# A change to a kernel

A Trainium2 kernel in Tile. Each change is traced through the code before it is run; then its result is given, and at the end why.

## The inputs

From the reference program:

~~~python
D_MODEL = 1024
BATCH = 1
SEQ = 1024
DEPTH = 1
DEC_BATCH = 8
DEC_SEQ = 1
PAST_LEN = 8192
PAGE_SIZE = 128
D_SSD = D_MODEL
SSD_HEADDIM = 64
H_SSD = D_SSD // SSD_HEADDIM
SSD_GROUPS = 2
SSD_STATE = 128
CONV_K = 4
CONV_DIM = D_SSD + 2 * SSD_GROUPS * SSD_STATE
SSD_CHUNK = 128
D_RWKV = D_MODEL
HD_RWKV = 64
H_RWKV = D_RWKV // HD_RWKV
W_RANK = 64
A_RANK = 64
G_RANK = 128
RWKV_PROJ = 3 * D_RWKV + W_RANK + A_RANK + G_RANK
RWKV_LN_EPS = 64e-5
D_IN = D_SSD + CONV_DIM + H_SSD + RWKV_PROJ + 2 * D_MODEL
N_MEM = 256
MEM_HEADS = 4
MEM_HD = D_MODEL // MEM_HEADS
N_KEYS = 128
N_EXPERTS = N_KEYS * N_KEYS
PEER_HEADS = 8
PEER_DKEY = 256
PEER_HALF = PEER_DKEY // 2
PEER_TOPK = 16
PEER_BLOCK = 128
NORM_EPS = 1e-6
kernel_name = 'hybrid_ssd_rwkv7_peer_decode_step'
~~~

The reference program's inputs, by name, type and shape:

~~~text
x_prompt: float32 [1, 1024, 1024]
x_sample: float32 [8, 1, 1024]
mem_prompt: float32 [1, 256, 1024]
state_ssm: float32 [1, 8, 16, 64, 128]
state_conv: float32 [1, 8, 3, 1536]
state_wkv: float32 [1, 8, 16, 64, 64]
state_shift: float32 [1, 8, 3328]
cache_mem_k: float32 [1, 8, 256, 4, 256]
cache_mem_v: float32 [1, 8, 256, 4, 256]
norm_mix_w: float32 [1, 1024]
w_in: float32 [1, 1024, 7952]
conv_w: float32 [1, 4, 1536]
conv_b: float32 [1, 1536]
dt_bias: float32 [1, 16]
a_log: float32 [1, 16]
d_skip: float32 [1, 16]
ssd_norm_w: float32 [1, 1024]
rwkv_mu: float32 [1, 3328]
rwkv_w0: float32 [1, 1024]
rwkv_w2: float32 [1, 64, 1024]
rwkv_a0: float32 [1, 1024]
rwkv_a2: float32 [1, 64, 1024]
rwkv_g2: float32 [1, 128, 1024]
rwkv_k_k: float32 [1, 1024]
rwkv_k_a: float32 [1, 1024]
rwkv_r_k: float32 [1, 16, 64]
rwkv_ln_w: float32 [1, 1024]
rwkv_ln_b: float32 [1, 1024]
w_out: float32 [1, 1024, 1024]
norm_mem_w: float32 [1, 1024]
mem_norm_w: float32 [1, 1024]
w_mk: float32 [1, 1024, 1024]
w_mv: float32 [1, 1024, 1024]
w_mq: float32 [1, 1024, 1024]
w_mo: float32 [1, 1024, 1024]
norm_ffn_w: float32 [1, 1024]
w_pq: float32 [1, 1024, 2048]
sub_keys: float32 [1, 8, 2, 128, 128]
expert_u: float32 [1, 16384, 1024]
expert_v: float32 [1, 16384, 1024]
norm_final_w: float32 [1024]
~~~

## The kernel

This version passes the check below. Parts that the changes do not touch are left out, as marked.

~~~python
import math
from contextlib import ExitStack
import concourse.bass as bass
from concourse import mybir
from concourse._compat import with_exitstack
F32 = mybir.dt.float32
F32R = mybir.dt.float32r
I32 = mybir.dt.int32
U32 = mybir.dt.uint32
BF = mybir.dt.bfloat16
AF = mybir.ActivationFunctionType
OP = mybir.AluOpType
AX = mybir.AxisListType
P = 128
D = 1024
NS = 8
GROUPS = ((0, 2), (2, 2), (4, 2), (6, 2))
TMAX = 256
Z0, XBC0, DT0, RW0, GS0, GR0 = 0, 1024, 2560, 2576, 5904, 6928
EC = math.exp(-0.5)
NCAND = 50
ROWS = ((0, 1, 16), (1, 1, 8), (2, 1, 5), (3, 1, 4), (4, 1, 3), (5, 3, 2), (8, 8, 1))
NQ3, NG4, NXA, NK1, NU, NUT, NVS, NW, NAC = 26, 6, 2, 5, 7, 9, 6, 5, 1
NQ3B, NSC = 5, 3
ORDER = 0
SATT = (0, 3)
MPOS = 2
SPLIT = (0,)
LATE_SLOTS = ((), tuple(range(64, 128)))
LEAD = 3
ACT_A = range(0, 32, 2)
SPLIT_V = 3
PB = 16
GATHERED = ((0, 1), (0,), ())
def ap4(a, offset, dims):
    return bass.AP(tensor=a.tensor, offset=a.offset + offset, ap=dims)
@with_exitstack
def decode_layer(ctx, tc, I, O):
    nc = tc.nc
    kept = ctx.enter_context(tc.tile_pool(name="kept", bufs=1))
    we = ctx.enter_context(tc.tile_pool(name="we", bufs=1))
    fronts = ctx.enter_context(ExitStack())
    rows_of = fronts.enter_context(tc.tile_pool(name="rows_of", bufs=1))
    const = fronts.enter_context(tc.tile_pool(name="const", bufs=1))
    wk = fronts.enter_context(tc.tile_pool(name="wk", bufs=1))
    psp = ctx.enter_context(tc.tile_pool(name="psp", bufs=1, space=bass.MemoryType.PSUM))
    dr = ctx.enter_context(tc.tile_pool(name="dr", bufs=1, space=bass.MemoryType.DRAM))
    V, S, G, T = nc.vector, nc.scalar, nc.gpsimd, nc.tensor
    load = nc.sync.dma_start
    uid = [0]
    of_experts = {"xa", "acc", "ssm", "act", "cf", "idx", "gate", "dg", "dgs", "six", "sgt", "sact", "ssf"}
    pools = {tag: rows_of for tag in ("U", "q3b", "sc", "gsum")}
    def t(tag, shape, bufs, dt=F32):
        uid[0] += 1
        return (we if tag in of_experts else pools.get(tag, pools.get("wd", wk))).tile(shape, dt, tag=tag, name=f"{tag}_{uid[0]}", bufs=bufs)
    def n_u():
        return NUT if "wd" in pools else NU
    def rowt():
        return t("U", [P, D], n_u())
    def q3():
        return t("q3", [P, 2, TMAX], NQ3)
    def q3b():
        return t("q3b", [P, 2, TMAX], NQ3B)
    def qw():
        return t("qw", [P, 2, TMAX + NS], 4)
    def g4():
        return t("g4", [P, D], NG4)
    def k1():
        return t("k1", [P, 256], NK1)
    def f2():
        return t("f2", [P, 512], 4)
    def pst(tag, bufs):
        uid[0] += 1
        return psp.tile([P, 512], F32, tag=tag, name=f"{tag}_{uid[0]}", bufs=bufs)
    def pp():
        return pst("pp", 2)
    def tp():
        return pst("tp", 1)
    def pg():
        return pst("pg", 1)
    def pc():
        return pst("pc", 2)
    def pv():
        uid[0] += 1
        return psp.tile([P, D], F32, tag="pv", name=f"pv_{uid[0]}", bufs=1)
    def mm(out, a, b, first=True, last=True):
        T.matmul(out, a, b, start=first, stop=last)
    def copy(out, in_, scale=None, bias=None):
        if bias is not None:
            S.activation(out, in_, AF.Identity, scale=scale if scale is not None else 1.0, bias=bias)
        else:
            S.activation(out, in_, AF.Copy, scale=scale if scale is not None else 1.0)
    def gtt(out, a, b, op):
        G.tensor_tensor(out, a, b, op=op)
    ident = kept.tile([P, P], F32, name="ident")
# ... lines 96 to 98 left out
    ones = kept.tile([P, P], F32, name="ones")
    G.memset(ones, 1.0)
    triu = const.tile([P, P], F32, name="triu")
    G.affine_select(out=triu, in_=ones, compare_op=OP.is_ge, fill=0.0, base=0,
                    pattern=[[1, P]], channel_multiplier=-1)
    maskg = const.tile([P, 2, 64], F32, name="maskg")
# ... lines 105 to 110 left out
    rmask = const.tile([P, TMAX // 64, 64], F32, name="rmask")
    G.memset(rmask, 1.0)
    G.memset(rmask[:, :, 0:1], 0.0)
    sel4 = const.tile([P, 2, 32], F32, name="sel4")
# ... lines 115 to 118 left out
    sel4t = const.tile([P, 2, P], F32, name="sel4t")
# ... lines 120 to 124 left out
    blk8 = kept.tile([P, NS], F32, name="blk8")
# ... lines 126 to 129 left out
    iota = kept.tile([P, P], F32, name="iota")
    G.iota(iota, pattern=[[1, P]], base=0, channel_multiplier=0, allow_small_or_imprecise_dtypes=True)
    niota = kept.tile([P, P], F32, name="niota")
    copy(niota, iota, scale=-1.0)
    iota50 = iota[:, :NCAND]
    eps = kept.tile([P, 4], F32, name="eps")
    for i, e in enumerate((1e-6, 16e-6, 64e-5, 0.0)):
        G.memset(eps[:, i:i + 1], e)
    halfc = const.tile([P, 1], F32, name="halfc")
    G.memset(halfc, -0.5 * EC)
    rows = g4()
    at, spots = 0, {}
# ... lines 142 to 151 left out
    cols = const.tile([P, at + at2], F32, name="cols")
# ... lines 153 to 157 left out
    def col(name, i, n=1):
        return cols[:, spots[name] + i:spots[name] + i + n]
# ... lines 160 to 165 left out
    ka1 = const.tile([P, 8], F32, name="ka1")
    V.tensor_scalar(ka1, col("rwkv_k_a", 0, 8), -1.0, 1.0, op0=OP.mult, op1=OP.add)
    omu = const.tile([P, 26], F32, name="omu")
    V.tensor_scalar(omu, col("rwkv_mu", 0, 26), -1.0, 1.0, op0=OP.mult, op1=OP.add)
    def rowb(dst, name, off, n, parts=P):
        load(dst, ap4(I[name], off, [[0, parts], [1, n]]))
    dtb = const.tile([P, 16], F32, name="dtb")
    rowb(dtb, "dt_bias", 0, 16)
    alog = const.tile([P, 16], F32, name="alog")
# ... lines 175 to 177 left out
    dsk = const.tile([P, 16], F32, name="dsk")
    rowb(dsk, "d_skip", 0, 16)
    finw = kept.tile([8, P], F32, name="finw")
    load(finw, ap4(I["norm_final_w"], 0, [[P, 8], [1, P]]))
    wdt = const.tile([P, 8, 16], F32, name="wdt")
    w_in = I["w_in"][0]
    load(wdt, w_in[:, DT0:DT0 + 16].rearrange("(k p) c -> p k c", p=P))
    st = const.tile([P, D], F32, name="st")
    G.memset(st, 0.0)
    rst = const.tile([P, 8, 64], F32, name="rst")
    G.memset(rst, 0.0)
    TT = [const.tile([P, 8, 64], F32, name=f"TT_{i}") for i in range(2)]
# ... lines 190 to 192 left out
    halo = const.tile([P, 12, 3], F32, name="halo")
    G.memset(halo, 0.0)
    shl = const.tile([P, 26], F32, name="shl")
    G.memset(shl, 0.0)
    x2_d = dr.tile([SEQ_ALL, D], F32, name="x2_d")
    xb_d = dr.tile([SEQ_ALL, D], F32, name="xb_d")
    kt_d = dr.tile([2, P, 4, 256], F32, name="kt_d")
    v_d = dr.tile([2, P, D], F32, name="v_d")
    nd_d = [dr.tile([TMAX // 2, 32, 32], F32, name=f"nd_{i}") for i in range(2)]
    td_d = [dr.tile([TMAX // 2, 32, 32], F32, name=f"td_{i}") for i in range(2)]
    def rstd(ss, n, w, scale, e):
        S.activation(ss[:n, :w], ss[:n, :w], AF.Sqrt, scale=scale, bias=eps[:n, e:e + 1])
        V.reciprocal(ss[:n, :w], ss[:n, :w])
    def sumsq(x, n, ss, j=None):
        j = f2().bitcast(BF) if j is None else j
        S.activation(j[:n, :], x, AF.Square, accum_out=ss)
    def weights(w, c0, n=256, split=False):
        x = Weights()
        for i in range(2):
            load(x.half[i][:, :, :n], w[i * 512:(i + 1) * 512, c0:c0 + n].rearrange("(k p) c -> p k c", p=P))
        return parts(x) if split else x
    def wtile(dt=F32):
        return t("w", [P, 4, 256], NW, dt)
    class Weights:
        def __init__(self):
            self.half = [wtile() for _ in range(2)]
        def of(self, k, s):
            return self.half[k // 4][:, k % 4, s]
    class Parts:
        def __init__(self, n):
            self.hi = [t("qw", [P, 2, TMAX + NS], 4, F32R) for _ in range(4)]
            self.lo = [t(tag, [P, D], bufs, F32R)[:, :3 * n].rearrange("p (k x) -> p k x", k=3)
                       for tag, bufs in (("U", n_u()), ("U", n_u()), ("xa", NXA))]
        def of(self, k, s):
            return self.hi[k // 2][:, k % 2, s], self.lo[k // 3][:, k % 3, s]
    def parts(wt):
        def row():
            return t("U", [P, D], n_u(), F32R).rearrange("p (k x) -> p k x", k=4)
        hi, lo = [], []
        for i, w in enumerate(wt.half):
            hi.append(row())
            copy(hi[i], w)
            lo.append(row() if i else wtile(F32R))
            V.tensor_tensor(lo[i], w, hi[i].bitcast(F32), op=OP.subtract)
        return [tuple(x[k // 4][:, k % 4, :] for x in (hi, lo)) for k in range(8)]
    def three(out, a, b, first, last):
        for i, (x, y) in enumerate(((a[0], b[0]), (a[0], b[1]), (a[1], b[0]))):
            mm(out, x, y, first and i == 0, last and i == 2)
    def to_cols(x, n, dst, t0, wname=None):
        for hf in range(2):
# ... lines 243 to 262 left out
    def by_channel(wt, j, h, n, p):
        for k in range(8):
            if isinstance(h, Parts):
                three(p[:, :n], [x[:, j * P:(j + 1) * P] for x in wt[k]], h.of(k, slice(0, n)), k == 0, k == 7)
            else:
                mm(p[:, :n], wt.of(k, slice(j * P, (j + 1) * P)), h[k // 2][:, k % 2, :n], k == 0, k == 7)
    def by_token(wt, h, t0, n, p, nw=256):
        for k in range(8):
            if isinstance(h, Parts):
                three(p[:n, :nw], h.of(k, slice(t0, t0 + n)), wt[k], k == 0, k == 7)
            else:
                mm(p[:n, :nw], h[k // 2][:, k % 2, t0:t0 + n], wt.of(k, slice(0, nw)), k == 0, k == 7)
    kt2_d = dr.tile([2, P, 8, P], F32, name="kt2_d")
    def memory():
        def cols4(dst, x, b):
            p = pv()
            for c in range(8):
                T.transpose(p[:, c * P:(c + 1) * P], x[:, c * P:(c + 1) * P], ident)
            for c in range(8):
                copy(dst[c // 4][:, c % 4, b * P:(b + 1) * P], p[:, c * P:(c + 1) * P], scale=col("mem_norm_w", c))
        def weights4(name, c0):
            w = [t("xa", [P, D], NXA).rearrange("p (k c) -> p k c", k=4) for _ in range(2)]
            for i in range(2):
                load(w[i], I[name][0, i * 512:(i + 1) * 512, c0:c0 + 256].rearrange("(k p) c -> p k c", p=P))
            return w
        mt = [rowt().rearrange("p (k x) -> p k x", k=4) for _ in range(2)]
        ss = t("ssm", [P, 2], 1)
        for b in range(2):
            x = rowt()
            load(x, I["mem_prompt"][0, b * P:(b + 1) * P, :])
            j = t("acc", [P, D], NAC)
            S.activation(j, x, AF.Square, accum_out=ss[:, b:b + 1])
            rstd(ss[:, b:b + 1], P, 1, 1.0 / D, 0)
            copy(x, x, scale=ss[:, b:b + 1])
            cols4(mt, x, b)
        kt = [rowt().rearrange("p (c m) -> p c m", c=4) for _ in range(2)]
        for i in range(4):
            w = weights4("w_mk", i * 256)
            p = pv()
            for j in range(2):
                for k in range(8):
                    mm(p[:, j * 512:j * 512 + 256], w[k // 4][:, k % 4, j * P:(j + 1) * P], mt[k // 4][:, k % 4, :],
                       k == 0, k == 7)
            copy(kt[i // 2][:, (i % 2) * 2:(i % 2) * 2 + 2, :], p.rearrange("p (j x) -> p j x", j=2)[:, :, 0:256])
        for i in range(2):
            load(kt_d[i], kt[i])
        for b in range(2):
            k = t("acc", [P, D], NAC)
            p = pv()
            for c in range(8):
                T.transpose(p[:, c * P:(c + 1) * P], kt[c // 4][:, c % 4, b * P:(b + 1) * P], ident)
            copy(k, p)
            load(O["mem_k_prompt"][0, 0, b * P:(b + 1) * P].rearrange("m h d -> m (h d)"), k)
        vt = [rowt() for _ in range(2)]
        for i in range(4):
            w = weights4("w_mv", i * 256)
            p = pv()
            for b in range(2):
                for k in range(8):
                    mm(p[:, b * 512:b * 512 + 256], mt[k // 4][:, k % 4, b * P:(b + 1) * P], w[k // 4][:, k % 4, :],
                       k == 0, k == 7)
            for b in range(2):
                copy(vt[b][:, i * 256:(i + 1) * 256], p[:, b * 512:b * 512 + 256])
        for b in range(2):
            load(v_d[b], vt[b])
            load(O["mem_v_prompt"][0, 0, b * P:(b + 1) * P].rearrange("m h d -> m (h d)"), vt[b])
    smp = {"raw": const.tile([P, 38, NS], F32, name="sraw"), "dt": const.tile([NS, 2, 16], F32, name="sdt"),
           "gl": const.tile([P, NS], F32, name="sgl"),
           "q": const.tile([P, 8, NS], F32, name="sqT"), "o": const.tile([P, 8, NS], F32, name="soT"),
           "sc": dr.tile([NS, 8, 256], F32, name="sc_d"), "x1": dr.tile([NS, D], F32, name="x1_d"),
           "ys": dr.tile([NS, D], F32, name="ys_d"), "yr": dr.tile([NS, D], F32, name="yr_d")}
    class Best:
        def __init__(self, n, nh):
            self.n, self.nh = n, nh
            x = q3b().rearrange("p j x -> p (j x)")
            self.s, self.i, self.f = (x[:, i * P:i * P + nh * 32].rearrange("p (h c k) -> p h c k", h=nh, c=2)
                                      for i in range(3))
            self.i = self.i.bitcast(U32)
            self.tops, self.posu = (x[:, 384 + i * 64:384 + i * 64 + nh * 16].rearrange("p (h k) -> p h k", h=nh)
                                    for i in range(2))
            self.posu = self.posu.bitcast(U32)
            self.posf, self.idf = (x[:, P + i * 64:P + i * 64 + nh * 16].rearrange("p (h k) -> p h k", h=nh)
                                   for i in range(2))
        def top16(self, x, v, i):
            V.max(v[:, 0:8], x)
            V.max_index(i[:, 0:8], v[:, 0:8], x)
            V.match_replace(x, v[:, 0:8], x, -3.0e38)
            V.max(v[:, 8:16], x)
            V.max_index(i[:, 8:16], v[:, 8:16], x)
        def add(self, sc, h):
            for j in range(2):
                self.top16(sc[:self.n, j * P:(j + 1) * P], self.s[:self.n, h, j, :], self.i[:self.n, h, j, :])
# ... lines 355 to 384 left out
    def front(gi):
        b0, nb = GROUPS[gi]
        sa, sm, sc_ = gi == 0, gi == 1, gi == 2
        TP = nb * P
        TT_ = TP + (NS if sa else 0)
        last = gi == len(GROUPS) - 1
        nch = TP // 64
        blocks = [(b * P, P) for b in range(nb)] + ([(TP, NS)] if sa or sm else [])
        body = blocks[:nb] if sa else blocks
        mg = [g4() for _ in blocks]
        def src_x(i):
            return I["x_prompt"][0, (b0 + i) * P:(b0 + i + 1) * P, :] if i < nb else I["x_sample"][:, 0, :]
        ss = t("ss", [P, 4], 4)
        for i, (t0, n) in enumerate(blocks):
# ... lines 399 to 404 left out
        for i, (t0, n) in enumerate(blocks):
# ... lines 406 to 410 left out
        def aside_satt(n):
            for _ in range(n if sc_ else 0):
                next(satt)
# ... lines 414 to 430 left out
        for b, (t0, n) in enumerate(blocks if sa else blocks[:nb]):
            for k in range(8):
                xs = [x.bitcast(F32) for x in hT.of(k, slice(t0, t0 + n))] if sa else [hT[k // 2][:, k % 2, t0:t0 + n]]
                for i, x in enumerate(xs):
                    mm(p[:n, b * 16:b * 16 + 16], x, wdt[:, k, :], k == 0 and i == 0, k == 7 and i == len(xs) - 1)
        def softplus(n, s):
            m = s.stop - s.start
# ... lines 438 to 477 left out
                def cw(k):
                    return col("conv_w", k * 12 + ct)
# ... lines 480 to 490 left out
        aside_satt(17)
        if last:
            p = tp()
            T.transpose(p[:36, :P], halo.rearrange("p c i -> p (c i)"), ident)
# ... lines 495 to 498 left out
        def ch(ct, t0, n):
            return xb[ct // 2][:, ct % 2, t0:t0 + n]
# ... lines 501 to 518 left out
            def hb(a, n=8):
                return a.unsqueeze(2).to_broadcast([P, n, 64])
            def h3(a):
                return a.rearrange("p (h c) -> p h c", c=64)
# ... lines 523 to 574 left out
        for b in range(nb):
            for g in range(2):
                s5 = slice(g * 512, g * 512 + 512)
                V.scalar_tensor_tensor(mg[b][:, s5], mg[b][:, s5], ssq[:, b:b + 1], ssdw[g], op0=OP.mult, op1=OP.mult)
        if last:
            for i in range(2):
                p = tp()
# ... lines 582 to 595 left out
        def mix(wt, ct0, dst):
            for j in range(2):
                ct = ct0 + j
                p = pp()
                by_channel(wt, j, hT, TT_, p)
                copy(dst[:, j, :TP], p[:, :TP], scale=omu[:, ct:ct + 1])
                if sa:
                    copy(smp["raw"][:, 12 + ct, :], p[:, TP:TT_])
                copy(shl[:, ct:ct + 1], p[:, TP - 1:TP])
                V.scalar_tensor_tensor(dst[:, j, 1:TP], p[:, 0:TP - 1], col("rwkv_mu", ct), dst[:, j, 1:TP],
                                       op0=OP.mult, op1=OP.add)
            V.tensor_tensor(dst[:, :, 0], dst[:, :, 0], sm_[:, ct0:ct0 + 2], op=OP.add)
# ... lines 608 to 613 left out
        npart = nch * 32
        ndg, tdg = nd_d[gi % 2], td_d[gi % 2]
        vq = [[q3b().rearrange("p j x -> p (j x)") for _ in range(2)] for _ in range(nb)]
        bo = t("bo", [P, 2, 16], 2)
        wc = t("wc", [P, 8, TMAX // 64], 2)
        LT, BK = [], []
        def c4(x):
            return x[:, :, :TP].rearrange("p j (c x) -> p j c x", x=64)
# ... lines 622 to 705 left out
                        l, bk = LT[2 * q + j], BK[2 * q + j]
                        for s in range(2):
                            sl = slice(s * 64, s * 64 + 64)
                            x = (c * 2 + j) * 64
                            mm(p[sl, x:x + 64], l[sl, 2 * b + c, 0:64], bk[sl, 2 * b + c, 64 - 64 * s:128 - 64 * s])
                nt = f2()
                copy(nt[:, :256], p[:, :256])
                n3 = nt[:, :256].rearrange("p (c j i) -> p c j i", c=2, j=2)
                for c in range(2):
                    for s in range(2):
                        for hf in range(2):
                            r0 = hf * nch * 16 + (2 * b + c) * 16 + s * 8 + 2 * q
                            r = s * 64 + hf * 32
                            load(ndg[r0:r0 + 2].rearrange("j t i -> t j i"), n3[r:r + 32, c, :, hf * 32:hf * 32 + 32])
        sn = g4().rearrange("p (a c) -> p a c", a=32)
        sf = g4()
        stt = sf.rearrange("p (a c) -> p a c", a=32)
        tmp = f2()
        load(sn[:npart], ndg[:npart])
        G.memset(sf[:npart], 0.0)
        G.memset(sf[:npart, ::33], 1.0)
        for i in range(31):
            m = 31 - i
            x = tmp[:npart, :m * (i + 1)].rearrange("p (a c) -> p a c", a=m)
            V.tensor_tensor(x, sn[:npart, i + 1:, i:i + 1].to_broadcast([npart, m, i + 1]),
                            stt[:npart, i:i + 1, 0:i + 1].to_broadcast([npart, m, i + 1]), op=OP.mult)
            V.tensor_tensor(stt[:npart, i + 1:, 0:i + 1], stt[:npart, i + 1:, 0:i + 1], x, op=OP.add)
        load(tdg[:npart], stt[:npart])
        for i in range(4):
            wt = weights(w_in, GS0 + i * 256, split=sa)
            s2 = slice(i * 256, i * 256 + 256)
            for b, (t0, n) in enumerate(body):
                p = pp()
                by_token(wt, hT, t0, n, p)
                th = f2()
                S.activation(th[:n, :256], p[:n, :256], AF.Tanh, scale=0.5)
                V.scalar_tensor_tensor(mg[b][:n, s2], th[:n, :256], 1.0, mg[b][:n, s2], op0=OP.add, op1=OP.mult)
        gg = [[q3().rearrange("p j x -> p (j x)") for _ in range(2)] for _ in range(nb)]
        for q in range(4):
            qs = slice(q * 256, q * 256 + 256)
            g2 = k1()
            load(g2, I["rwkv_g2"][0, :, qs])
            wt = weights(w_in, GR0 + q * 256, split=sa)
            for b, (t0, n) in enumerate(body):
                p = pp()
                by_token(wt, hT, t0, n, p)
                th = f2()
                S.activation(th[:n, :256], p[:n, :256], AF.Tanh, scale=0.5)
                p2 = pc()
                if b < nb:
                    mm(p2[:, :256], lor[:, 1, t0:t0 + n], g2)
                    V.scalar_tensor_tensor(gg[b][q // 2][:, (q % 2) * 256:(q % 2) * 256 + 256], th[:, :256], 1.0,
                                           p2[:, :256], op0=OP.add, op1=OP.mult)
                else:
                    mm(p2[:n, :256], smp["gl"], g2)
                    V.scalar_tensor_tensor(th[:n, :256], th[:n, :256], 1.0, p2[:n, :256], op0=OP.add, op1=OP.mult)
                    gy = f2()
                    load(gy[:n, :256], smp["yr"][:, qs])
                    V.tensor_tensor(gy[:n, :256], th[:n, :256], gy[:n, :256], op=OP.mult)
                    V.tensor_tensor(mg[nb][:n, qs], mg[nb][:n, qs], gy[:n, :256], op=OP.add)
        if gi == 0 and MPOS == 0:
            memory()
            keys()
        lnw = []
        for hh in range(2):
            x = g4()
            rowb(x[:, 0:512], "rwkv_ln_w", hh * 512, 512)
            rowb(x[:, 512:1024], "rwkv_ln_b", hh * 512, 512)
            lnw.append(x)
        def scan(b):
            yq = [q3().rearrange("p j x -> p (j x)") for _ in range(2)]
            for c in range(2):
                ch_ = 2 * b + c
                cr = slice(c * 64, c * 64 + 64)
                sls = [slice(s * 64, s * 64 + 64) for s in range(2)]
                tx = t("tx", [64, D], 1)
                tw = f2()
                t32 = tx[0:32, 0:D].rearrange("p (f s a j) -> p f s a j", f=2, s=2, a=8)
                tr = tx[32:64, 0:D].rearrange("p (f s a j) -> p f s a j", f=2, s=2, a=8)
                n21 = tw[0:32].rearrange("p (s a j) -> p s a j", s=2, a=8)
                wsb = tw[32:64].rearrange("p (s a j) -> p s a j", s=2, a=8)
                for hf in range(2):
                    r0 = hf * nch * 16 + ch_ * 16
                    load(t32[:, hf].rearrange("p s a j -> p (s a) j"), tdg[r0:r0 + 16].rearrange("x t j -> t x j"))
                V.transpose(tx[32:64, 0:D], tx[0:32, 0:D])
                tt = TT[ch_ % 2]
                for s in range(2):
                    copy(tt[s * 64:s * 64 + 32, :, 0:32], tr[:, 0, s])
                    copy(tt[s * 64 + 32:s * 64 + 64, :, 32:64], tr[:, 1, s])
                km = f2().rearrange("p (a x) -> p a x", a=8)
                E = [[q3().rearrange("p j (a x) -> p (j a) x", x=P) for _ in range(2)] for _ in range(2)]
                for g in range(2):
                    g4_ = slice(4 * g, 4 * g + 4)
                    for s, sl in enumerate(sls):
                        p = (pg, pc)[s]()
                        for a in range(4):
                            mm(p[:, a * P:(a + 1) * P], BK[4 * g + a][sl, ch_, :], LT[4 * g + a][sl, ch_, :])
                        p4 = p.rearrange("p (a m x) -> p a m x", a=4, m=2)
                        b_ = 64 - 64 * s
                        copy(n21[:, s, g4_], p4[b_:b_ + 32, :, 0, 32:64])
                        V.tensor_tensor(E[s][g][:, :, 64:128], p4[:, :, 1, :],
                                        maskg[:, 1, None, :].to_broadcast([P, 4, 64]), op=OP.mult)
                        V.tensor_tensor(km[sl, g4_, :], p4[sl, :, 0, :],
                                        maskg[sl, 0, None, :].to_broadcast([64, 4, 64]), op=OP.mult)
                    p = tp()
                    for a in range(4):
                        T.transpose(p[:, a * P:(a + 1) * P], BK[4 * g + a][:, ch_, :], ident)
                    p4 = p.rearrange("p (a s x) -> p a s x", a=4, s=2)
                    for s in range(2):
                        copy(E[s][g][:, :, 0:64], p4[:, :, s, :])
                p = tp()
                for s in range(2):
                    for a in range(8):
                        x = (s * 8 + a) * 32
                        mm(p[0:32, x:x + 32], n21[:, s, a, :], t32[:, 0, s, a, :])
                copy(wsb, p[0:32, :].rearrange("p (s a j) -> p s a j", s=2, a=8))
                p = tp()
                for s in range(2):
                    for a in range(8):
                        mm(p[s * 64:s * 64 + 32, a * 32:a * 32 + 32], wsb[:, s, a, :], tr[:, 1, s, a, :])
                for s in range(2):
                    sl = slice(s * 64, s * 64 + 32)
                    copy(tt[sl, :, 32:64], p[sl, :256].rearrange("p (a j) -> p a j", a=8))
                uv = g4().rearrange("p (s x) -> p s x", s=2)
                def by_parity(x):
                    return x.rearrange("p (a s v) -> p s a v", s=2, v=64)
# ... lines 832 to 879 left out
            for hh in range(2):
# ... lines 881 to 891 left out
                V.tensor_tensor(mg[b][:, hh * 512:hh * 512 + 512], mg[b][:, hh * 512:hh * 512 + 512], y, op=OP.add)
        def final_states():
            for i in range(2):
                p = tp()
                for j in range(4):
                    T.transpose(p[0:64, j * P:(j + 1) * P], rst[:, 4 * i + j, :], ident)
                o = f2()
                copy(o[0:64, :], p[0:64, :])
                load(O["wkv_prompt"][0, 0, 8 * i:8 * i + 8].rearrange("h v k -> v h k"),
                     o[0:64, :].rearrange("p (h k) -> p h k", h=8))
            p = tp()
            T.transpose(p[:26, :P], shl, ident)
            o = f2()
            copy(o[:26, :P], p[:26, :P])
            load(ap4(O["shift_prompt"], 0, [[P, 26], [1, P]]), o[:26, :P])
        def rest(bl):
            nl = len(bl)
            TP = nl * P
            TT_ = TP + (NS if sm else 0)
            mg_ = [mg[b] for b in bl] + mg[nb:]
            body = [(i * P, P) for i in range(nl)] + ([(TP, NS)] if sm else [])
            def project(w, src, smp_src=None):
                for i in range(4):
                    wt = weights(w, i * 256)
                    s2 = slice(i * 256, i * 256 + 256)
                    for b, (t0, n) in enumerate(body):
                        p = pp()
                        if b == nl and smp_src:
                            by_token(wt, smp_src, 0, n, p)
                        else:
                            by_token(wt, src, t0, n, p)
                        V.tensor_tensor(mg_[b][:n, s2], p[:n, :256], mg_[b][:n, s2], op=OP.add)
            mT = [qw() for _ in range(4)]
            for b, (t0, n) in enumerate(body):
                to_cols(mg_[b][:n, :], n, mT, t0)
            for b, (t0, n) in enumerate(body):
                load(mg_[b][:n, :], src_x(bl[b] if b < nl else nb))
            project(I["w_out"][0], mT)
            def norm(scale_cb):
                ss = t("ss", [P, 4], 4)
                for i, (t0, n) in enumerate(body):
                    sumsq(mg_[i][:n, :], n, ss[:n, i:i + 1])
                rstd(ss, P, nl, 1.0 / D, 0)
                if len(body) > nl:
                    rstd(ss[:, nl:], NS, 1, 1.0 / D, 0)
                for i, (t0, n) in enumerate(body):
                    scale_cb(i, t0, n, ss[:n, i:i + 1])
            h2 = [qw() for _ in range(4)]
            def mem_norm(i, t0, n, r):
                x = g4()
                copy(x[:n, :], mg_[i][:n, :], scale=r)
                to_cols(x[:n, :], n, h2, t0, "norm_mem_w")
            norm(mem_norm)
            qT = [q3() for _ in range(4)]
            for i in range(4):
                wt = weights(I["w_mq"][0], i * 256)
                for j in range(2):
                    p = pp()
                    by_channel(wt, j, h2, TT_, p)
                    copy(qT[i][:, j, :TP], p[:, :TP])
                    if sm:
                        copy(smp["q"][:, 2 * i + j, :], p[:, TP:TT_])
            if sm:
                load(smp["x1"], mg_[nl][:NS, :])
                body = body[:nl]
            if sc_:
                body = body + [(TP, NS)]
                mg_.append(g4())
                load(mg_[nl][:NS, :], smp["x1"])
            TT_ = TP + (NS if sc_ else 0)
            nbs = len(body)
            if gi == 0 and bl[0] == 0 and MPOS == 3:
                memory()
                keys()
            kt = [q3() for _ in range(4)]
            vt = [[q3().rearrange("p j x -> p (j x)") for _ in range(2)] for _ in range(2)]
            for i in range(2):
                for j in range(2):
                    load(kt[2 * i + j], kt_d[i, :, 2 * j:2 * j + 2, :])
                    load(vt[i][j], v_d[i, :, j * 512:j * 512 + 512])
            oT = [qw() for _ in range(4)]
            for b in range(nl):
                t0 = b * P
                pr = [q3() for _ in range(2)]
                sx = t("sx", [P, 2, 4], 2)
                for hp in range(2):
                    p = pg()
                    for h2_ in range(2):
                        h = hp * 2 + h2_
                        for k in range(2):
                            c = 2 * h + k
                            mm(p[:, h2_ * 256:h2_ * 256 + 256], qT[h][:, k, t0:t0 + P], kt[c // 2][:, c % 2, :],
                               k == 0, k == 1)
                    p3 = p.rearrange("p (h m) -> p h m", h=2)
                    nm = sx[:, 0, hp * 2:hp * 2 + 2]
                    V.tensor_reduce(nm, p3, axis=AX.X, op=OP.max)
                    V.tensor_scalar(nm, nm, -1.0 / 16, None, op0=OP.mult)
                    for h2_ in range(2):
                        h = hp * 2 + h2_
                        S.activation(pr[hp][:, h2_, :], p3[:, h2_, :], AF.Exp, scale=1.0 / 16, bias=sx[:, 0, h:h + 1],
                                     accum_out=sx[:, 1, h:h + 1])
                V.reciprocal(sx[:, 1, :], sx[:, 1, :])
                for hp in range(2):
                    V.tensor_tensor(pr[hp], pr[hp], sx[:, 1, 2 * hp:2 * hp + 2].unsqueeze(2).to_broadcast([P, 2, 256]),
                                    op=OP.mult)
                prT = [q3().rearrange("p j (a x) -> p (j a) x", x=P) for _ in range(2)]
                for i in range(2):
                    p = tp()
                    for j in range(4):
                        x = i * 4 + j
                        T.transpose(p[:, j * P:(j + 1) * P], pr[x // 4][:, x // 2 % 2, (x % 2) * P:(x % 2) * P + P], ident)
                    copy(prT[i], p.rearrange("p (x t) -> p x t", x=4))
                for i in range(2):
                    p = pp()
                    for j in range(4):
                        d = i * 4 + j
                        for k in range(2):
                            mm(p[:, j * P:(j + 1) * P], vt[k][d // 4][:, d % 4 * P:d % 4 * P + P], prT[d // 4][:, (d // 2) % 2 * 2 + k, :],
                               k == 0, k == 1)
                    p4 = p.rearrange("p (a j t) -> p a j t", a=2, j=2)
                    for a in range(2):
                        copy(oT[i * 2 + a][:, :, t0:t0 + P], p4[:, a])
            project(I["w_mo"][0], oT, [smp["o"][:, 2 * i:2 * i + 2, :] for i in range(4)])
            r0 = b0 * P
            xbT = [qw() if sc_ else q3() for _ in range(4)]
            row0 = [(b0 + b) * P for b in bl] + ([SEQ_ALL - NS] if sc_ else [])
            ffnw = g4()
            rowb(ffnw, "norm_ffn_w", 0, D)
            def ffn_norm(i, t0, n, r):
                load(x2_d[row0[i]:row0[i] + n, :], mg_[i][:n, :])
                x = g4()
                V.scalar_tensor_tensor(x[:n, :], mg_[i][:n, :], r, ffnw[:n, :], op0=OP.mult, op1=OP.mult)
                load(xb_d[row0[i]:row0[i] + n, :], x[:n, :])
                to_cols(x[:n, :], n, xbT, t0)
            norm(ffn_norm)
            kT = [q3().rearrange("p j (a x) -> p (j a) x", x=P) for _ in range(4)]
            for i in range(4):
                load(kT[i], kt2_d[i // 2, :, i % 2 * 4:i % 2 * 4 + 4, :])
            got = [(t("idx", [P, 8, 16], 5, I32), t("gate", [P, 8, 16], 4)) for _ in bl]
            for h in range(8):
                if h % 4 == 0:
                    best = [Best(P, 4) for _ in bl]
                wt = weights(I["w_pq"][0], h * 256)
                qh = q3()
                for j in range(2):
                    p = pp()
                    by_channel(wt, j, xbT, TT_, p)
                    copy(qh[:, j, :TP], p[:, :TP])
                    if sc_:
                        qs8 = t("qs8", [P, 2, NS], 2) if j == 0 else qs8
                        copy(qs8[:, j, :], p[:, TP:TT_])
                for b, (t0, n) in enumerate(body):
                    p = pc()
                    for j in range(2):
                        x = h * 2 + j
                        mm(p[:n, j * P:(j + 1) * P], qh[:, j, t0:t0 + n] if b < nl else qs8[:, j, :],
                           kT[x // 4][:, x % 4, :])
                    sc = t("sc", [P, 256], NSC)
                    copy(sc[:n, :], p[:n, :256])
                    if b < nl:
                        best[b].add(sc, h % 4)
                    else:
                        load(smp["sc"][:, h, :], sc[:n, :])
                if h % 4 == 3:
                    hs = slice(h - 3, h + 1)
                    for b in range(nl):
                        best[b].pairs(got[b][0][:, hs], got[b][1][:, hs])
            res = [(row0[b], P) + got[b] for b in range(nl)]
            if sc_:
                res.append((row0[nl], NS) + sample_choice())
            return res
        if gi in SPLIT and ORDER:
            res = []
            for b in range(nb):
                scan(b)
                if gi == 0 and b == 0 and MPOS:
                    memory()
                    keys()
                res += rest([b])
        else:
            for b in range(nb):
                scan(b)
                if gi == 0 and b + 1 == MPOS:
                    memory()
                    keys()
            if last and ORDER == 0:
                final_states()
            res = [x for b in range(nb) for x in rest([b])] if gi in SPLIT else rest(list(range(nb)))
        if last and ORDER:
            final_states()
        return res
    def b8(x, off, n):
        return ap4(x, off, [[0, NS], [n, 16], [1, n]])
    def sample_recurrences():
        def xa():
            return t("acc", [P, D], NAC)
        def sp():
            return pv()[:, 0:512]
        def bc(x):
            return x.unsqueeze(2).to_broadcast([P, x.shape[1], NS])
        raw = smp["raw"]
        A, B = (t("xa", [P, D], NXA) for _ in range(2))
        vec = A[:, 0:384].rearrange("p (c v b) -> p c v b", c=8, v=6)
        xc8 = A[:, 384:480].rearrange("p (c b) -> p c b", b=NS)
        tmp = A[:, 480:688].rearrange("p (c b) -> p c b", b=NS)
        rws = A[:, 688:896].rearrange("p (c b) -> p c b", b=NS)
        lo = A[:, 896:912].rearrange("p (c b) -> p c b", b=NS)
        hs = B[:, 0:288].rearrange("p (b i c) -> p c i b", i=3, c=12)
        shs = B[:, 288:496].rearrange("p (b c) -> p c b", c=26)
        w1 = B[:, 496:560].rearrange("p (c b) -> p c b", b=NS)
        w2 = B[:, 560:624].rearrange("p (c b) -> p c b", b=NS)
        w3 = B[:, 624:688]
        r = xa()
        src = I["state_conv"][0].rearrange("b i (c k) -> (b i c) k", k=P)
        for i in range(3):
            load(r[:96, i * P:(i + 1) * P], src[i * 96:(i + 1) * 96, :])
        src = I["state_shift"][0].rearrange("b (c k) -> (b c) k", k=P)
        for i in range(2):
            load(r[:104, (3 + i) * P:(4 + i) * P], src[i * 104:(i + 1) * 104, :])
        p = sp()
        for i in range(3):
            T.transpose(p[:, i * 96:(i + 1) * 96], r[:96, i * P:(i + 1) * P], ident[:96, :96])
        for i in range(2):
            T.transpose(p[:, 288 + i * 104:288 + (i + 1) * 104], r[:104, (3 + i) * P:(4 + i) * P], ident[:104, :104])
        copy(B[:, 0:496], p[:, 0:496])
        acc, th = tmp[:, 0:12], tmp[:, 12:24]
        V.tensor_tensor(acc, raw[:, 0:12], bc(col("conv_w", 36, 12)), op=OP.mult)
        V.tensor_tensor(acc, acc, bc(col("conv_b", 0, 12)), op=OP.add)
        for k in range(3):
            V.tensor_tensor(th, hs[:, :, k, :], bc(col("conv_w", k * 12, 12)), op=OP.mult)
            V.tensor_tensor(acc, acc, th, op=OP.add)
        S.activation(th, acc, AF.Tanh)
        V.scalar_tensor_tensor(xc8, th, 1.0, acc, op0=OP.add, op1=OP.mult)
        sx = dr.tile([NS, 1536], F32, name="sx_d")
        sd = dr.tile([2, NS, 16], F32, name="sd_d")
        sy = smp["ys"]
        for c0 in (0, 4, 8):
            p = sp()
            for j in range(4):
                T.matmul(p[:NS, j * P:(j + 1) * P], xc8[:, c0 + j, :], ident, start=True, stop=True)
            o = xa()
            copy(o[:NS, 0:512], p[:NS, :])
            load(sx[:, c0 * P:(c0 + 4) * P], o[:NS, 0:512])
        sdt = smp["dt"]
        load(sd[0], sdt[:, 0, :])
        S.activation(sdt[:, 1, :], sdt[:, 1, :], AF.Exp)
        load(sd[1], sdt[:, 1, :])
        pk = rowt()
        x = pk[:, 0:64]
# ... lines 1141 to 1208 left out
        sr = dr.tile([6, NS, D], F32, name="sr_d")
# ... lines 1210 to 1233 left out
            def kb(x):
                return x[:, None, :].to_broadcast([P, 16, 64])
            def vb(x):
                return x.unsqueeze(2).to_broadcast([P, 16, 64])
# ... lines 1238 to 1278 left out
    def sample_attention():
# ... lines 1280 to 1285 left out
        def rows(name, b):
            x = [wtile().rearrange("p a b -> p (a b)") for _ in range(2)]
            for m in range(2):
                load(x[m], I[name][0, b, m * P:(m + 1) * P].rearrange("p h d -> p (h d)"))
            return x
# ... lines 1291 to 1320 left out
        for b in range(NS):
            x = rows("cache_mem_v", b)
            for m in range(2):
                for i in range(2):
                    mm(po[i][:40, :], prm[m][:, b, i, :], x[m][:, i * 512:i * 512 + 512], b == 0 and m == 0,
                       b == NS - 1 and m == 1)
            yield
        so = qs
# ... lines 1329 to 1334 left out
        copy(smp["o"], p[:, :64].rearrange("p (d b) -> p d b", d=8))
        while True:
            yield
    U_tab, V_tab = I["expert_u"][0], I["expert_v"][0]
    def gather(dst, table, idx):
        G.indirect_dma_start(out=dst, out_offset=None, in_=table,
                             in_offset=bass.IndirectOffsetOnAxis(ap=idx, axis=0))
    def dot(u, x, out):
        V.tensor_tensor_reduce(out=u, in0=u, in1=x, scale=1.0, scalar=0.0, op0=OP.mult, op1=OP.add, accum_out=out)
    def finish(y, n, dst):
        tail = "wd" in pools
        ss = t("ssf", [P, 1], 2)
        sumsq(y[:n, :], n, ss[:n, :], t("xa", [P, D], NXA) if tail else rowt())
        rstd(ss, n, 1, 1.0 / D, 0)
        if tail:
            p = [tp(), pg()]
        else:
            p = pv()
            p = [p[:, 0:512], p[:, 512:1024]]
        for i in range(8):
            mm(p[i // 4][:, i % 4 * P:(i % 4 + 1) * P], ident[:8, i:i + 1].to_broadcast([8, P]), finw)
        for i in range(2):
            s = slice(i * 512, (i + 1) * 512)
            V.scalar_tensor_tensor(y[:n, s], y[:n, s], ss[:n, 0:1], p[i][:n, :], op0=OP.mult, op1=OP.mult)
        load(dst, y[:n, :])
    def start(choice):
        r0, n, idx, gate = choice
        x = t("xa", [P, D], NXA)
        load(x, xb_d[r0:r0 + P, :])
        return dict(x=x, act=t("act", [P, P], 2), cf=t("cf", [P, P], 5), r0=r0, idx=idx,
                    ix=idx.rearrange("p h k -> p (h k)"), gt=gate.rearrange("p h k -> p (h k)"))
    def u_step(z, k):
        u = rowt()
        gather(u, U_tab, z["ix"][:, k:k + 1])
        dot(u, z["x"], z["act"][:, k:k + 1])
        if k % PB == PB - 1:
            s = slice(k - PB + 1, k + 1)
            S.activation(z["cf"][:, s], z["act"][:, s], AF.Gelu)
            V.tensor_tensor(z["cf"][:, s], z["cf"][:, s], z["gt"][:, s], op=OP.mult)
    def v_step(z, k, slots=()):
        if k == 0:
            if slots:
                z["pv"] = pv()
            z["acc"] = t("acc", [P, D], NAC)
            load(z["acc"], x2_d[z["r0"]:z["r0"] + P, :])
        v = rowt()
        gather(v, V_tab, z["ix"][:, k:k + 1])
        cf = z["cf"][:, k:k + 1]
        if k in slots:
            dg = t("dg", [P, P], 2)
            copy(dg, ident, scale=cf)
            for hf in range(2):
                s = slice(hf * 512, (hf + 1) * 512)
                mm(z["pv"][:, s], dg, v[:, s], k == slots[0], k == slots[-1])
        else:
            V.scalar_tensor_tensor(z["acc"], v, cf, z["acc"], op0=OP.mult, op1=OP.add)
        if k == P - 1:
            if slots:
                V.tensor_tensor(z["acc"], z["pv"], z["acc"], op=OP.add)
            finish(z["acc"], P, O["y_prompt"][0, z["r0"]:z["r0"] + P, :])
    def experts(chosen, v=()):
        state = []
        steps = [(i, k) for i in range(len(chosen)) for k in range(P)]
        for n in range(len(steps) + PB):
            if n < len(steps):
                i, k = steps[n]
                if k == 0:
                    state.append(start(chosen[i]))
                u_step(state[i], k)
            if n >= PB and steps[n - PB][0] in v:
                i, k = steps[n - PB]
                v_step(state[i], k)
        return state
    def spread(cmat, blocks):
        for b, z in blocks:
            parts, ii = (t("vs", [P, 512], NVS) for _ in range(2))
            parts = parts[:, 0:384].rearrange("p (i k) -> p i k", i=3)
            ix = z["idx"].rearrange("p h k -> p (h k)")
            hi, lo = (ii[:, i * P:(i + 1) * P].bitcast(I32) for i in range(2))
            V.tensor_scalar(hi, ix, 7, None, op0=OP.arith_shift_right)
            V.tensor_scalar(lo, ix, P - 1, None, op0=OP.bitwise_and)
            V.tensor_copy(parts[:, 0, :], lo)
            V.tensor_copy(parts[:, 1, :], hi)
            p = tp()
            for i, x in enumerate((parts[:, 0, :], parts[:, 1, :], z["cf"])):
                T.transpose(p[:, i * P:(i + 1) * P], x, ident)
            by = t("by", [P, 3, P], 2)
            copy(by[:, 0, :], p[:, 0:P], scale=-1.0)
            copy(by[:, 1:3, :], p[:, P:384].rearrange("p (i x) -> p i x", i=2))
            for t0 in range(0, P, 4):
                ra, rb = (t("vs", [P, 512], NVS).rearrange("p (a x) -> p a x", a=4) for _ in range(2))
                if t0 // 4 in ACT_A:
                    for a in range(4):
                        S.activation(ra[:, a, :], iota, AF.Abs, bias=by[:, 0, t0 + a:t0 + a + 1])
                    S.activation(ra, ra, AF.Relu, scale=-1.0, bias=ones[:, 0:1])
                else:
                    V.tensor_tensor(ra, niota[:, None, :].to_broadcast([P, 4, P]),
                                    by[:, 0, t0:t0 + 4].unsqueeze(2).to_broadcast([P, 4, P]), op=OP.is_equal)
                for a in range(4):
                    V.tensor_scalar(rb[:, a, :], iota, by[:, 1, t0 + a:t0 + a + 1], by[:, 2, t0 + a:t0 + a + 1],
                                    op0=OP.is_equal, op1=OP.mult)
                p = tp() if t0 // 4 % 2 else pg()
                for a in range(4):
                    mm(p[:, a * P:(a + 1) * P], ra[:, a, :], rb[:, a, :])
                copy(cmat[:, :, b * P + t0:b * P + t0 + 4], p.rearrange("p (a x) -> p x a", a=4))
    def dense_sum(blocks, cmat):
        nt = len(blocks) * P
        acc = []
        for b in range(len(blocks)):
            acc.append((pc(), pc()) if b % 2 == 0 else (pp(), pp()))
        for c in range(P):
            v = rowt()
            load(v, V_tab[c * P:(c + 1) * P, :])
            if c % SPLIT_V == 0:
                for hf in range(2):
                    for b in range(len(blocks)):
                        mm(acc[b][hf], cmat[:, c, b * P:(b + 1) * P], v[:, hf * 512:(hf + 1) * 512], c == 0, c == P - 1)
                yield
                continue
            ch, cl = (t("cs", [P, 2 * P], 4, F32R) for _ in range(2))
            copy(ch[:, :nt], cmat[:, c, :nt])
            V.tensor_tensor(cl[:, :nt], cmat[:, c, :nt], ch[:, :nt].bitcast(F32), op=OP.subtract)
            for hf in range(2):
                s = slice(hf * 512, (hf + 1) * 512)
                vh, vl = (t("vs", [P, 512], NVS, F32R) for _ in range(2))
                copy(vh, v[:, s])
                V.tensor_tensor(vl, v[:, s], vh.bitcast(F32), op=OP.subtract)
                for b in range(len(blocks)):
                    bs = slice(b * P, (b + 1) * P)
                    for i, (x, y) in enumerate(((ch, vh), (ch, vl), (cl, vh))):
                        mm(acc[b][hf], x[:, bs], y, c == 0 and i == 0, c == P - 1 and i == 2)
            yield
        ys = []
        for b, z in enumerate(blocks):
            y = rowt()
            load(y, x2_d[z["r0"]:z["r0"] + P, :])
            for hf in range(2):
                s = slice(hf * 512, (hf + 1) * 512)
                V.tensor_tensor(y[:, s], acc[b][hf], y[:, s], op=OP.add)
            ys.append(y)
        for z, y in zip(blocks, ys):
            finish(y, P, O["y_prompt"][0, z["r0"]:z["r0"] + P, :])
    def sample_choice():
        sc = k1()
        load(sc[:64, :], smp["sc"].rearrange("t h x -> (t h) x"))
        best = Best(64, 1)
        best.add(sc, 0)
        f = k1()
        pi, pf = f[:64, 0:16].bitcast(I32), f[:64, 16:32]
        best.pairs(pi[:, None, :], pf[:, None, :])
        ix = t("six", [P, 8], 1, I32)
        gt = t("sgt", [P, 8], 1)
        for x, y, dt in ((pi, ix, I32), (pf, gt, F32)):
            d = dr.tile([64, 16], dt, name=f"sch_{dt.name if hasattr(dt, 'name') else dt}")
            load(d, x)
            load(y, d.rearrange("p (a k) -> (p a) k", a=2))
        return ix, gt
    def sample_experts(r0, n, ix, gt):
# ... lines 1493 to 1512 left out
        finish(y, NS, O["y_sample"][:, 0, :])
    def keys():
        for i in range(2):
            x = rowt()
            load(x.rearrange("p (x d) -> p x d", x=8),
                 I["sub_keys"][0].rearrange("h c k d -> k (h c) d")[:, i * 8:i * 8 + 8, :])
            p = pv()
            for c in range(8):
                T.transpose(p[:, c * P:(c + 1) * P], x[:, c * P:(c + 1) * P], ident)
            o = t("acc", [P, D], NAC)
            copy(o, p)
            load(kt2_d[i], o.rearrange("p (x k) -> p x k", x=8))
    def prompts(chosen):
        return [c for c in chosen if c[1] == P]
    def samples(chosen):
        for c in chosen:
            if c[1] < P:
                sample_experts(*c)
    late = []
    chosen = front(0)
    sample_recurrences()
    for gi in range(1, len(GROUPS)):
        ahead = front(gi)
        z = experts(prompts(chosen), GATHERED[gi - 1])
        late += [x for i, x in enumerate(z) if i not in GATHERED[gi - 1]]
        samples(chosen)
        chosen = ahead
    for slots in LATE_SLOTS:
        z = late.pop(0)
        for k in range(P):
            v_step(z, k, slots)
    fronts.close()
    rows_late = ctx.enter_context(tc.tile_pool(name="rows_late", bufs=1, reuse_waits="tile"))
    for tag in ("U", "cs", "by"):
        pools[tag] = rows_late
    pools["wd"] = ctx.enter_context(tc.tile_pool(name="wd", bufs=1, reuse_waits="tile"))
    cmat = t("cmat", [P, P, 2 * P], 1)
    chosen = prompts(chosen)
    z = start(chosen[0])
    for k in range(P):
        u_step(z, k)
    late.append(z)
    z = start(chosen[1])
    late.append(z)
    dense = late[:2]
# ... lines 1558 to 1560 left out
    for n in range(P // PB + LEAD):
        for k in range(n * PB, n * PB + PB):
            if k < P:
                steps.append((u_step, k))
            if n >= LEAD:
                steps.append((v_step, k - LEAD * PB))
    for step, k in steps[:LEAD * PB]:
        step(late[-1], k)
    steps = steps[LEAD * PB:]
    at = 0
# ... lines 1571 to 1574 left out
SEQ_ALL = 1024 + NS
_INS = ['x_prompt', 'x_sample', 'mem_prompt', 'state_ssm', 'state_conv', 'state_wkv', 'state_shift', 'cache_mem_k',
# ... lines 1577 to 1580 left out
_OUTS = [('y_prompt', (1, 1024, 1024)), ('y_sample', (8, 1, 1024)), ('ssm_prompt', (1, 1, 16, 64, 128)),
# ... lines 1582 to 1585 left out
def kernel(**inputs):
# ... lines 1587 to 1592 left out
    for name in _INS:
        a = _np.ascontiguousarray(inputs[name])
        arrays[f"in_{name}_dram"] = a
        ins[name] = nc.dram_tensor(f"in_{name}_dram", a.shape, mybir.dt.from_np(a.dtype), kind="ExternalInput").ap()
    for i, (name, shape) in enumerate(_OUTS):
        outs[name] = nc.dram_tensor(f"out_{i}_dram", shape, F32, kind="ExternalOutput").ap()
    with _tile.TileContext(nc, schedule_with_timeline_sim=True) as tc:
        decode_layer(tc, ins, outs)
    r = _run(nc, [arrays], core_ids=[0])
    return tuple(r.results[0][f"out_{i}_dram"] for i in range(len(_OUTS)))
~~~

## The check

Each version is built for the chip and then run in the instruction-level simulator with its race detector on. The run must end, and the outputs must be finite and agree with the reference within bounds. A version can fail by a data race, a semaphore race, a deadlock, NaN or inf, wrong values, a read of memory that it has not written, or a refusal by the build. The simulator fills memory that was never written with NaN and refuses most reads of bytes that still belong to an earlier tile. Tile gives a tile its slot at its first write; tiles of one tag take their slots in the order in which the code first writes them, while other ready work may be reordered; a deadlock over slots is found when the kernel is built.

## Change 1, to the kernel above

~~~diff
--- before.py
+++ after.py
@@ -22,10 +22,8 @@
 ROWS = ((0, 1, 16), (1, 1, 8), (2, 1, 5), (3, 1, 4), (4, 1, 3), (5, 3, 2), (8, 8, 1))
 NQ3, NG4, NXA, NK1, NU, NUT, NVS, NW, NAC = 26, 6, 2, 5, 7, 9, 6, 5, 1
 NQ3B, NSC = 5, 3
-ORDER = 0
 SATT = (0, 3)
-MPOS = 2
-SPLIT = (0,)
+SERIAL = (0,)
 LATE_SLOTS = ((), tuple(range(64, 128)))
 LEAD = 3
 ACT_A = range(0, 32, 2)
@@ -763,9 +761,6 @@
                     load(gy[:n, :256], smp["yr"][:, qs])
                     V.tensor_tensor(gy[:n, :256], th[:n, :256], gy[:n, :256], op=OP.mult)
                     V.tensor_tensor(mg[nb][:n, qs], mg[nb][:n, qs], gy[:n, :256], op=OP.add)
-        if gi == 0 and MPOS == 0:
-            memory()
-            keys()
         lnw = []
         for hh in range(2):
             x = g4()
@@ -960,9 +955,6 @@
                 load(mg_[nl][:NS, :], smp["x1"])
             TT_ = TP + (NS if sc_ else 0)
             nbs = len(body)
-            if gi == 0 and bl[0] == 0 and MPOS == 3:
-                memory()
-                keys()
             kt = [q3() for _ in range(4)]
             vt = [[q3().rearrange("p j x -> p (j x)") for _ in range(2)] for _ in range(2)]
             for i in range(2):
@@ -1060,24 +1052,19 @@
             if sc_:
                 res.append((row0[nl], NS) + sample_choice())
             return res
-        if gi in SPLIT and ORDER:
+        if gi in SERIAL:
             res = []
             for b in range(nb):
                 scan(b)
-                if gi == 0 and b == 0 and MPOS:
+                if gi == 0 and b == 0:
                     memory()
                     keys()
                 res += rest([b])
         else:
             for b in range(nb):
                 scan(b)
-                if gi == 0 and b + 1 == MPOS:
-                    memory()
-                    keys()
-            if last and ORDER == 0:
-                final_states()
-            res = [x for b in range(nb) for x in rest([b])] if gi in SPLIT else rest(list(range(nb)))
-        if last and ORDER:
+            res = rest(list(range(nb)))
+        if last:
             final_states()
         return res
     def b8(x, off, n):
~~~

### Trace

1. The diff in order.
   - Constants: `ORDER`, `MPOS` and `SPLIT` go; `SERIAL = (0,)` arrives.
   - The `MPOS == 0` and `MPOS == 3` calls of `memory()` and `keys()` go. Neither ran with `MPOS = 2`.
   - Block loop, gi=0: the order was scan(0), scan(1), memory, keys, rest([0]), rest([1]). It becomes scan(0), memory, keys, rest([0]), scan(1), rest([1]). The tags touched include `q3`, `q3b`, `g4`, `U`, `qw`, `xa`, `acc` and PSUM `pv`, `pg`, `pc`, `tp`, `pp`.
   - gi=1..3: scans, then one `rest(list(range(nb)))`. `final_states()` moves from before rest to after it in gi=3.

2. Names. Do any readers of removed names remain? In the printed text, `ORDER`, `MPOS` and `SPLIT` were read only in the changed hunks. `SERIAL` is a module constant defined before use. Omitted lines cannot be checked; the printed ones close this.

3. DRAM producers. `rest([0])` loads `kt_d`, `v_d` and `kt2_d`. `memory()` writes `kt_d[i]` and `v_d[b]`, and `keys()` writes `kt2_d[i]`. Both calls are traced before `rest([0])`, so Tile records the read-after-write dependencies.

4. `final_states()` in gi=3. It reads `rst` and `shl`, last written by the scans and `mix`, and `rest` writes neither. It takes `tp` and `f2` tiles only for short spans. Moving it after rest leaves its values unchanged.

5. Scan state order in gi=0. `TT[ch_ % 2]` and `rst` carry state from scan(0) to scan(1), and the printed body of `rest` writes neither. `mg[1]` is not touched by `rest([0])`, since `mg_ = [mg[b] for b in bl] + mg[nb:]` gives mg[0] and mg[2], and `body` has one entry. The values would stay correct if the instructions can be placed.

6. `g4`, 6 slots. During `rest([0])`, scan(1) still needs mg[0]'s successor mg[1] and the two `lnw` tiles. Does the pair `ffnw` plus `x` in `ffn_norm` fit? mg[2] holds the sample rows. With `sa`, `body = blocks[:nb]`, and rest has no sample entry because `sm` is false, so the printed gate loops and rest do not use mg[2]. Live at that point: mg[0], mg[1], lnw 2, ffnw, x = 6. That fits, as far as the printed lines show.

7. `q3b`, 5 slots. `vq` is 4 tiles. After scan(0), `vq[1]` keeps 2 for scan(1). `Best(P, 4)` takes one at h=0 and one at h=4: at most 4. This closes on the printed lines; `pairs` is omitted.

8. `U`, 7 slots, in `memory()`: mt 2, a rotating x, kt 2, vt 2, at most 7. These are released when the call's readers finish. Any U tile held between the two scans is in omitted lines. `xa` takes two per `weights4` and `acc` one, each released after its last access.

9. `q3`, 26 slots. What is live when `rest([0])` starts, before scan(1)?
   - `gg` is `[[q3()... for _ in range(2)] for _ in range(nb)]`, 4 tiles. `gg[1]`, 2 tiles, was filled in the GR0 loop for the second block.
   - `LT` and `BK` are indexed `2 * q + j` and `4 * g + a`, so there are 8 of each. Each is addressed `[sl, ch_, :]` with 4 chunks by 128 columns, 512 words, the `q3` size. Their allocation is in omitted lines.
   - The arithmetic locates them: inside `scan`, gg 4, yq 2 and E 4 make 10, and 10 + 16 = 26 = `NQ3`. No other printed tag of that size has room: `f2` 4, `qw` 4, `q3b` 5, `vs` 6.
   - scan(1) reads LT and BK at `ch_` 2 and 3, in the same tiles as chunks 0 and 1. All 16 therefore stay live across `rest([0])`.

   Held: 16 + 2 = 18. Free for `rest([0])`: 8.

10. The first trips of `rest([0])` through `q3`. `qT` takes 4, leaving 4. The load loop writes kt[0], vt[0][0], kt[1], vt[0][1], leaving 0. Next in tag order is kt[2].
    - Can anything be released? With nl=1, head 0 reads qT[0] and kt[0], and head 1 reads qT[1] and kt[1] (`c = 2 * h + k`, `kt[c // 2]`). The hp=0 matmuls go into `pg` without a `q3` slot, so those 4 slots come free.
    - kt[2], vt[1][0], kt[3], vt[1][1] take them. Held in rest: qT[2], qT[3], kt[2], kt[3] and vt 4, which is 8. Again 0 free.

11. The next `q3` first write is `pr[0]`, in `S.activation(pr[hp][:, h2_, :], p3[:, h2_, :], AF.Exp, ...)`. Can a slot come free for it?
    - qT[2], qT[3], kt[2], kt[3] are released after the hp=1 matmuls. Those write a second `pg()` tile, and `pg` is `pst("pg", 1)`, one slot.
    - That slot is held by hp=0's scores until the Exp has read them, and the Exp is what writes `pr[0]`.
    - The `vt` tiles wait for `prT`, which comes from `pr`.
    - LT, BK and gg[1] wait for scan(1). Its `yq` and `E` are also `q3` tiles, first written after `pr[0]` in tag order.

    So `pr[0]` waits for a slot, the slot for the hp=1 matmuls, those for `pg`, and `pg` for `pr[0]`. Eight slots are one short of nine.

12. Did the old order avoid this? There both scans preceded rest, so LT, BK and gg were all released. `rest([0])` then needed at most qT 4, kt 4, vt 4, pr 2, prT 2 = 16 of 26. That shows why the moved call, and not rest itself, creates the shortage.

13. Weighing. DRAM producers, state order, `g4` and `q3b` close on the printed lines. The `q3` cycle does not depend on timing, because first-write order within the tag is fixed and the single `pg` slot closes the loop. Its one inferred premise is that LT and BK are 16 `q3` tiles, which the exact sum of 26 supports. The forecast is a slot deadlock in front(0), at the first `pr` tile of `rest([0])`, found when the kernel is built.

Verdict before the run: it deadlocks (chance of passing: 9 in 100).

### Result

The version deadlocked.

~~~text
DeadlockException: Deadlock detected!
Tile tx_851_5361 (needed by I-5363, InstDMACopy from kernel.py::784) is waiting for a slot of tag 'tx' of pool 'wk' (bufs=1); all of that tag's slots are held by tx_830_5149.
Tile w_729_4605 (needed by I-4607, InstDMACopy from kernel.py::210) is waiting for a slot of tag 'w' of pool 'wk' (bufs=5); all of that tag's slots are held by w_722_4576, w_723_4577, w_725_4590, w_726_4591, w_728_4604.
Tile q3_711_4516 (needed by I-4526, InstActivation from kernel.py::983) is waiting for a slot of tag 'q3' of pool 'wk' (bufs=26); all of that tag's slots are held by q3_320_2051, q3_321_2052, q3_322_2060, q3_323_2061, q3_363_2306, q3_364_2307, q3_365_2315, q3_366_2316, q3_406_2561, q3_407_2562, q3_408_2570, q3_409_2571, q3_449_2816, q3_450_2817, q3_451_2825, q3_452_2826, q3_502_3215, q3_503_3216, q3_681_4398, q3_682_4399, q3_701_4498, q3_702_4499, q3_703_4500, q3_704_4501, q3_705_4502, q3_706_4503.
Tile pg_715_4528 (needed by I-4529, InstMatmult from kernel.py::85) is waiting for a slot of tag 'pg' of pool 'psp' (bufs=1); all of that tag's slots are held by pg_714_4519.
Tile pv_2429_13966 (needed by I-13967, InstMatmult from kernel.py::85) is waiting for a slot of tag 'pv' of pool 'psp' (bufs=1); all of that tag's slots are held by pv_2185_12733.
If the tiles on a line above must be live at the same time, raise bufs= for their tag or give some of them another tag.
  line 1586, in kernel: with _tile.TileContext(nc, schedule_with_timeline_sim=True) as tc:
~~~

## Trying a fix

Step 11 found it: `q3_711` is `pr[0]`, `pg_715` the hp=1 scores behind `pg_714`; the 26 holders are its 18 plus 8. Alternating `pg` and `pc` breaks the cycle. `xbT`, `kT` and `qh` would likewise need nine of eight, so `xbT` moves to `qw`.

~~~diff
--- before.py
+++ after.py
@@ -968,5 +968,5 @@
                 sx = t("sx", [P, 2, 4], 2)
                 for hp in range(2):
-                    p = pg()
+                    p = (pg, pc)[hp]()
                     for h2_ in range(2):
                         h = hp * 2 + h2_
@@ -1006,5 +1006,5 @@
             project(I["w_mo"][0], oT, [smp["o"][:, 2 * i:2 * i + 2, :] for i in range(4)])
             r0 = b0 * P
-            xbT = [qw() if sc_ else q3() for _ in range(4)]
+            xbT = [qw() if sc_ or gi in SERIAL else q3() for _ in range(4)]
             row0 = [(b0 + b) * P for b in bl] + ([SEQ_ALL - NS] if sc_ else [])
             ffnw = g4()
~~~

With hp=1 scores in `pc`, `qT` and `kt` retire before `pr[0]`; `vt` 4, `pr` 2 and `prT` 2 exactly fill eight slots. Later `kT` 4 plus `qh` fit, and `xbT` takes the four `qw` slots that `oT` has left. No buffer count grows. The remaining risk is `pairs` and the unprinted scan lines, which may hold further tiles of `q3` or `g4` between the two scans. Chance of passing: 84 in 100.

The patched version passed the check.

The run confirms that the patched version builds and passes; it was not run on a chip. It cures the fault with both block passes kept serial. No run tested either hunk alone, so the need for the `xbT` move rests on the count. It gives up some freedom: `mT` of the next block, also a `qw` tile, must wait for slots that `xbT` holds. The 18 held tiles include `LT`/`BK`, allocated in left-out lines.

## Why change 1 failed

Tiles of one tag are first written in code order, so a phase put between two passes has only the slots that the second pass does not still hold, and each of its first writes needs a free slot or a release that does not itself wait for that write. Such a release may stand later in the code: in the patched version the hp=1 matmuls come after the first write of `pr[0]`, and what they release serves it. The rule comes from the check's terms on slots. Before the change both scans ran ahead of `rest`, so the tiles that the second scan reads were released first.

On a chip. The build stops while the instructions are being ordered, so no program exists and nothing reaches a chip.

The trace in hindsight. The forecast was right. Steps 9 to 11 decide the case and hold: 16 + 2 = 18 held, 26 - 18 = 8 free, and 2 `qT`, 2 `kt` and 4 `vt` fill them.

Step 9 inferred the `LT`/`BK` allocation, which stands in left-out lines, from the tile size and the sum of 26; the four groups of four in the holder list support it. Steps 6, 7 and 8 also lean on left-out lines. The patched version builds with the scans and `rest` still alternating, so the tags of those steps bring no deadlock in that order. Step 5 is wrong about `TT`, though the verdict does not turn on it: the printed lines of `scan` write three of the four 32 by 32 blocks in each half of `tt` anew for every chunk, so those blocks carry nothing from scan(0) to scan(1).

The trace stops at the first blocked tile and does not reach the second shortage, that of `xbT`, `kT` and `qh`.

To carry over. When a phase is moved between two passes that share long-lived tiles, count the slots of each tag that the second pass still holds, then walk the moved phase's first writes in order to its end, single-slot PSUM tags included.
